# A change to a kernel

A Trainium2 kernel in raw Bass. Each change is traced through the code before it is run; then its result is given, and at the end why.

## The inputs

From the reference program:

~~~python
D_MODEL = 1024
BATCH = 1
SEQ = 128
DEPTH = 2
DEC_BATCH = 1
DEC_SEQ = 128
PAST_LEN = 128
GRID_W = 64
NA_HEADS = 8
NA_HEAD_DIM = 64
NA_WIDTH = NA_HEADS * NA_HEAD_DIM
NA_WIN_ROWS_MAX = 8
NA_WIN_COLS = 16
NA_QBLOCK_COLS = NA_WIN_COLS
NA_KBAND_COLS = 2 * NA_WIN_COLS
ROPE_BASE = 10000.0
CTX_QBLOCK = 128
SSM_HEADS = 8
SSM_HEAD_DIM = 64
SSM_INNER = SSM_HEADS * SSM_HEAD_DIM
SSM_GROUPS = 2
SSM_STATE = 64
SSM_CONV = 3
SSM_CONV_DIM = SSM_INNER + 2 * SSM_GROUPS * SSM_STATE
SSM_CHUNK = 128
GMLP_GROUPS = 4
GMLP_WIDTH = 512
GMLP_CHUNK = 128
GMLP_GROUP_DIM = GMLP_WIDTH // GMLP_GROUPS
N_BRANCHES = 3
MOE_GROUPS = 4
MOE_EXPERTS_PER_GROUP = 8
MOE_EXPERTS = MOE_GROUPS * MOE_EXPERTS_PER_GROUP
MOE_TOP_K = 2
MOE_D_FF = 256
DEEPNORM_ALPHA = (2 * DEPTH) ** 0.25
DEEPNORM_BETA = (8 * DEPTH) ** -0.25
LN_EPS = 1e-5
RMS_EPS = 1e-5
OFF_Q = 0
OFF_K = OFF_Q + NA_WIDTH
OFF_V = OFF_K + NA_WIDTH
OFF_Z = OFF_V + NA_WIDTH
OFF_XBC = OFF_Z + SSM_INNER
~~~

The reference program's inputs, by name, type and shape:

~~~text
x_prompt: float32 [1, 128, 1024]
x_sample: float32 [1, 128, 1024]
cache_k: float32 [1, 2, 8, 128, 64]
cache_v: float32 [1, 2, 8, 128, 64]
state_ssm: float32 [1, 2, 2, 8, 64, 64]
c: float32 [1, 1024]
c_ctx: float32 [1024]
w_ada: float32 [2, 1024, 6144]
b_ada: float32 [2, 6144]
w_in: float32 [2, 1024, 6928]
na_rpb: float32 [2, 8, 15, 31]
ssm_conv_w: float32 [2, 3, 768]
ssm_conv_b: float32 [2, 768]
ssm_a_log: float32 [2, 2, 8]
ssm_dt_bias: float32 [2, 2, 8]
ssm_d: float32 [2, 8]
ssm_norm_g: float32 [2, 512]
gmlp_ln_g: float32 [2, 512]
gmlp_ln_b: float32 [2, 512]
gmlp_ws: float32 [2, 4, 128, 128]
gmlp_bs: float32 [2, 4, 128]
w_branch: float32 [2, 3, 512, 1024]
w_o: float32 [2, 1024, 1024]
ln_g: float32 [2, 2, 1024]
ln_b: float32 [2, 2, 1024]
moe_w_coarse: float32 [2, 1024, 4]
moe_w_fine: float32 [2, 1024, 32]
moe_w1: float32 [2, 32, 1024, 256]
moe_w3: float32 [2, 32, 1024, 256]
moe_w2: float32 [2, 32, 256, 1024]
~~~

## The kernel

This version passes the check below. Parts that the changes do not touch are left out, as marked.

~~~python
from contextlib import ExitStack
import numpy as np
import concourse.bass as bass
from concourse import mybir
F32 = mybir.dt.float32
F32R = mybir.dt.float32r
BF16 = mybir.dt.bfloat16
I32 = mybir.dt.int32
ALU = mybir.AluOpType
ACT = mybir.ActivationFunctionType
X = mybir.AxisListType.X
P = 128
D = 1024
DC = D // P
L = 2
ALPHA = (2 * L) ** 0.25
EPS = 1e-5
TINY = 1e-30
BIG = 1e30
GRID_W = 64
WIN = 16
HEADS = 8
HD = 64
NW = HEADS * HD
BC = NW // P
RPB_R, RPB_C = 15, 31
N_ADA = 6
E = 32
EG, EPG = 4, 8
FF = 256
HALF = NW
OFF = dict(q=0, k=512, v=1024, z=1536, xbc=2048, tail=2560, u=2832, gv=3344, gate=3856)
TAIL = 272
SLOTS = 4
PIECE = 2048
GATES = [[("gate", b, n, h) for n in range(2) for h in range(2)] for b in range(3)]
BRANCH = [[("branch", b, n) for n in range(2)] for b in range(3)]
ADA = [("ada", s, c) for s in range(N_ADA) for c in range(4)]
SMALL_AT = 3
PIECES = (ADA[:4 * SMALL_AT] + [("ws",)] + ADA[4 * SMALL_AT:]
          + [(w, h) for w in ("q", "k", "v", "z", "xbc", "tail", "u", "gv") for h in range(2)]
          + GATES[0] + BRANCH[0] + GATES[2] + GATES[1] + BRANCH[2] + BRANCH[1]
          + [("wo", c) for c in range(4)] + [("router",)])
MOE0 = len(PIECES)
ORDER = (0, 2, 1)
FILL = [(w, h) for w in ("z", "xbc", "tail", "u", "gv") for h in range(2)] + GATES[0][:2]
SCAN_FILL = GATES[2][1:] + GATES[1]
RAW = 1 + PIECES.index(ADA[-1])
PARTS = 3
SPLIT = PIECES[RAW:]
BODY = [("up", 0, 0), ("up", 0, 1)]
for _e in range(1, EPG):
    BODY += [("up", _e, 0), ("up", _e, 1), ("down", _e - 1)]
BODY += [("down", EPG - 1)]
assert MOE0 % SLOTS == 0 and len(BODY) % SLOTS == 0 and len(SPLIT) % PARTS == 0 and len(BODY) % PARTS == 0
ROUNDS = 2
def incs(piece):
    return 32 if piece[0] == "up" else 16
def slot_count(pieces, k):
    return sum(incs(pieces[i]) for i in range(k % SLOTS, k + 1, SLOTS))
LOAD_A = [slot_count(PIECES, k) for k in range(MOE0)]
LOAD_B = [slot_count(BODY, k) for k in range(len(BODY))]
FULL_A = LOAD_A[-SLOTS:]
FULL_B = LOAD_B[-SLOTS:]
assert len(set(FULL_A)) == 1
WIDTH = [{"tail": 4 * TAIL, "router": DC * 36}.get(p[0], PIECE) for p in SPLIT]
class Loop:
    def __init__(self, a, b):
        self.a, self.b, self.layer = a, b, a + ROUNDS * EG * b
    def mixer(self, l, n):
        return l * self.layer + n
    def moe(self, l, rnd, g, n):
        return l * self.layer + g * self.b + (self.a + rnd * EG * self.b + n)
    def after(self, l, n):
        return l * self.layer + (ROUNDS * EG * self.b + n)
N_LOAD = [Loop(FULL_A[i], FULL_B[i]) for i in range(SLOTS)]
N_SLOT = Loop(MOE0 // SLOTS, len(BODY) // SLOTS)
N_PART = Loop(len(SPLIT) // PARTS, len(BODY) // PARTS)
N_E = Loop(0, EPG)
N_G = Loop(0, 1)
# ... lines 81 to 83 left out
    def odd(name):
        plan.append((name, side[0]))
        side[0] = 4 + (side[0] - 3) % 4
    main = [0]
    def even(name):
        plan.append((name, main[0]))
        main[0] = (main[0] + 1) % 4
# ... lines 91 to 103 left out
    def gates(b):
        for h in range(2):
            for s in range(2):
                even(f"gate{b}{h}{s}")
    def branch(b):
        for s in range(2):
            odd(f"yT{b}{s}") if b == 0 else plan.append((f"yT{b}{s}", (6, 4)[b - 1] + s))
        for n in range(2):
            for s in range(2):
                even(f"br{b}{n}{s}")
# ... lines 114 to 170 left out
PLAN = make_plan()
USE = {}
# ... lines 173 to 176 left out
LOOP_USES = [0, 0, 0, 0, 2, 1, 2 + EPG, 2 + EPG]
AFTER = [sum(1 for n, b in PLAN if b == i and n.startswith("g2_")) for i in range(8)]
N_BANK = [Loop(a, b) for a, b in zip(_uses, LOOP_USES)]
SUM_BANK, UP_BANK, TURN_BANK = 4, 6, 7
CONST = dict(ident=128, upto=128, since=128, after=128, before=128, window=128, cos=64, sin=64, rev4=4, rev8=8, iota=128)
def const_array():
# ... lines 183 to 200 left out
    out["rev4"] = np.tile(4.0 - np.arange(4), (P, 1))
    out["rev8"] = np.tile(8.0 - np.arange(8), (P, 1))
    out["iota"] = np.tile(np.arange(128.0), (P, 1))
    return np.concatenate([np.asarray(out[n], np.float32) for n in CONST], 1)
def bc(ap, axis, n):
    a = ap.unsqueeze(axis)
    shape = list(a.shape)
    shape[axis] = n
    return a.to_broadcast(shape)
def hybrid_backbone(nc, A, O):
    with ExitStack() as ctx:
        def sb(name, shape):
            return ctx.enter_context(nc.sbuf_tensor(name, shape, F32))
        def sem(name):
            return ctx.enter_context(nc.semaphore(name))
        bank = [ctx.enter_context(nc.psum_tensor(f"bank{i}", [P, 512], F32)) for i in range(8)]
        raw = sb("raw", [P, SLOTS, PIECE])
        wh = [ctx.enter_context(nc.sbuf_tensor(f"wh{i}", [P, PIECE], F32R)) for i in range(PARTS)]
        wl = [ctx.enter_context(nc.sbuf_tensor(f"wl{i}", [P, PIECE], F32R)) for i in range(PARTS)]
        cst = sb("cst", [P, sum(CONST.values())])
        x = sb("x", [P, 2, D])
        hTh = ctx.enter_context(nc.sbuf_tensor("hTh", [P, DC, 2 * P], F32R))
        hTl = ctx.enter_context(nc.sbuf_tensor("hTl", [P, DC, 2 * P], F32R))
# ... lines 224 to 253 left out
        need = ctx.enter_context(nc.sbuf_tensor("need", [1, 1], I32))
        def region(name, kb, *tensors):
            start = (nc.sbuf_base + 31) // 32 * 32
            sb(name, [P, kb * 256])
            assert start + kb * 1024 == nc.sbuf_base
            return [nc.alloc_sbuf_tensor_at(n, shape, dt, offset=start + o * 1024) for n, shape, dt, o in tensors]
# ... lines 260 to 283 left out
        qT, kT, cTk, S, pT, yTh, yTl, W, eb, ctS, cbm, lnrow = region(
            "turned", 14,
            ("qT", [HD, 4, P], F32, 0), ("kT", [HD, 4, P], F32, 2), ("cTk", [HD, 4, P], F32, 4),
            ("S", [P, 4, 2 * P], F32, 6),
            ("pT", [P, 2, 4, P], F32, 10),
            ("yTh", [P, BC, 2 * P], F32R, 0), ("yTl", [P, BC, 2 * P], F32R, 4),
# ... lines 290 to 300 left out
        bias_rows = nc.dram_tensor("bias_rows", (L, P, HEADS, P), F32).ap()
# ... lines 302 to 306 left out
        slot_full = [sem(f"slot_full{i}") for i in range(SLOTS)]
# ... lines 308 to 311 left out
        full = [sem(f"full{i}") for i in range(8)]
# ... lines 313 to 355 left out
        st_ready = sem("st_ready")
        seg_in = sem("seg_in")
        seg_exp = sem("seg_exp")
        eb_exp = sem("eb_exp")
        W_ready = sem("W_ready")
        ct_done = sem("ct_done")
        y_sem = sem("y_sem")
        var_ready = sem("var_ready")
        root_done = sem("root_done")
        hT_full = sem("hT_full")
        hT_high = sem("hT_high")
        rt_in = sem("rt_in")
        rt_exp = sem("rt_exp")
        zero_ready = sem("zero_ready")
        x2_ready = sem("x2_ready")
        onehot_ready = sem("onehot_ready")
        need_ready = sem("need_ready")
        sel_ready = sem("sel_ready")
        selT_ready = sem("selT_ready")
        xg_act = sem("xg_act")
        xg_dve = sem("xg_dve")
        sil_done = sem("sil_done")
        hid_ready = sem("hid_ready")
        hidT_high = sem("hidT_high")
        hidT_low = sem("hidT_low")
        yg_high = sem("yg_high")
        yg_low = sem("yg_low")
        out_stored = sem("out_stored")
        pe_waited = sem("pe_waited")
        pool_waited = sem("pool_waited")
        sp_waited = sem("sp_waited")
        act_waited = sem("act_waited")
        dve_waited = sem("dve_waited")
        block = ctx.enter_context(nc.Block())
        def lay(ap, l):
            return ap[bass.ds(l, 1)].squeeze(0)
        def bank_full(eng, l, name):
            b, n, after = USE[name]
            eng.wait_ge(full[b], N_BANK[b].after(l, n + 1) if after else N_BANK[b].mixer(l, n + 1))
            return bank[b]
        def bank_free(eng, l, name):
            b, n, after = USE[name]
            eng.wait_ge(free[b], N_BANK[b].after(l, n + 1) if after else N_BANK[b].mixer(l, n + 1))
            return bank[b]
        def fills(ins, name):
            ins.then_inc(full[USE[name][0]], 1)
        def frees(ins, name):
            ins.then_inc(free[USE[name][0]], 1)
        def loop_uses(b, l, rnd, g, n):
            return N_BANK[b].moe(l, rnd, g, n + 1 - AFTER[b])
        class Tally:
            def __init__(self, eng):
                self.eng, self.sems, self.counts = eng, [], []
                self.times = 1
            def count(self, sem, n):
                for i, s in enumerate(self.sems):
                    if s is sem:
                        self.counts[i] += n * self.times
                        return
                self.sems.append(sem)
                self.counts.append(n * self.times)
            def __call__(self, ins, sem, n=1):
                ins.then_inc(sem, n)
                self.count(sem, n)
            def skip(self):
                for s, n in zip(self.sems, self.counts):
                    self.eng.sem_inc(s, n)
        def rounds(eng, waited, l, one_round, before_skip):
            eng.sem_inc(waited, 1)
            one_round(Tally(eng), 0)
            eng.wait_ge(need_ready, l + 1)
            eng.sem_inc(waited, 1)
            more = eng.value_load(need[0:1, 0:1], min_val=0, max_val=1)
            tally = Tally(eng)
            with eng.If(more > 0):
                one_round(tally, 1)
            with eng.Else():
                before_skip()
                tally.skip()
        def groups(eng, start, body):
            def one_round(tally, rnd):
                start(tally, rnd, 0)
                tally.times = EG - 1
                with eng.Fori(0, EG - 1) as g:
                    body(tally, rnd, g, True)
                tally.times = 1
                body(tally, rnd, EG - 1, False)
            return one_round
        @block.sync
        def _(sp):
            def source(l, piece):
                kind = piece[0]
                if kind == "ada":
                    s, c = piece[1:]
                    w = lay(A["w_ada"], l).rearrange("(p c) n -> p c n", c=DC)
                    return w[:, 2 * c:2 * c + 2, s * D:(s + 1) * D]
                if kind == "ws":
                    return lay(A["gmlp_ws"], l).rearrange("g i j -> i g j")
                w = lay(A["w_in"], l).rearrange("(p c) n -> p c n", c=DC)
                if kind in OFF and kind != "gate":
                    n = TAIL if kind == "tail" else 512
                    return w[:, 4 * piece[1]:4 * piece[1] + 4, OFF[kind]:OFF[kind] + n]
                if kind == "gate":
                    o = OFF["gate"] + piece[1] * D + piece[2] * 512
                    return w[:, 4 * piece[3]:4 * piece[3] + 4, o:o + 512]
                if kind == "branch":
                    n = piece[2]
                    return lay(A["w_branch"], l)[piece[1]].rearrange("(p c) n -> p c n", c=BC)[:, :, n * 512:(n + 1) * 512]
                if kind == "wo":
                    w = lay(A["w_o"], l).rearrange("(p c) n -> p c n", c=DC)
                    return w[:, 2 * piece[1]:2 * piece[1] + 2, :]
                return lay(A["router"], l).rearrange("(p c) n -> p c n", c=DC)
            sp.dma_start(cst[:, :], A["consts"]).then_inc(once, 16)
            sp.dma_start(x[:, 0, :], A["x_prompt"][0]).then_inc(once, 16)
            sp.dma_start(x[:, 1, :], A["x_sample"][0]).then_inc(once, 16)
            sp.dma_start(cs[:, 0, :], A["c_ctx"].rearrange("(p c) -> p c", c=DC)).then_inc(once, 16)
            sp.dma_start(cs[:, 1, :], A["c"][0].rearrange("(p c) -> p c", c=DC)).then_inc(once, 16)
            with sp.Fori(0, L) as l:
                for i, piece in enumerate(PIECES):
                    src = source(l, piece)
                    n = src.shape[1] * src.shape[2]
                    dst = raw[:, i % SLOTS, 0:n].rearrange("p (c n) -> p c n", n=src.shape[2])
                    sp.wait_ge(slot_free[i % SLOTS], N_SLOT.mixer(l, i // SLOTS + 1))
                    sp.dma_start(dst, src).then_inc(slot_full[i % SLOTS], 16)
                def load_round(tally, rnd):
                    tally.times = EG
                    with sp.Fori(0, EG) as g:
                        load_group(tally, rnd, g)
                def load_group(tally, rnd, g):
                    for i, (kind, e, *h) in enumerate(BODY):
                        s = i % SLOTS
                        sp.wait_ge(slot_free[s], N_SLOT.moe(l, rnd, g, i // SLOTS + 1))
                        if kind == "up":
                            for n, w in enumerate(("moe_w1", "moe_w3")):
                                src = lay(A[w], l)[bass.ds(g * EPG + e, 1)].squeeze(0).rearrange("(p c) f -> p (c f)", c=DC)
                                tally(sp.dma_start(raw[:, s, n * 1024:(n + 1) * 1024],
                                                   src[:, h[0] * 1024:(h[0] + 1) * 1024]), slot_full[s], 16)
                        else:
                            src = lay(A["moe_w2"], l)[bass.ds(g * EPG + e, 1)].squeeze(0)
                            tally(sp.dma_start(raw[:, s, :], src.rearrange("(p c) n -> p (c n)", c=2)), slot_full[s], 16)
                def loads_used():
                    for s in range(SLOTS):
                        sp.wait_ge(slot_free[s], N_SLOT.moe(l, 1, 0, 1))
                    sp.sem_inc(sp_waited, 1)
                rounds(sp, sp_waited, l, load_round, loads_used)
            sp.wait_ge(x_ready, 4 * L + 1)
            sp.dma_start(O["y_prompt"][0], x[:, 0, :]).then_inc(out_stored, 16)
            sp.wait_ge(x_ready, 4 * L + 2)
            sp.dma_start(O["y_sample"][0], x[:, 1, :]).then_inc(out_stored, 16)
            sp.wait_ge(out_stored, 32)
        N_PARAM = 11
        @block.gpsimd
        def _(pool):
            pool.sem_inc(stores_done, 1)
            for n in range(L):
                for qr in range(2):
                    for kr in range(2):
                        src = bass.AP(tensor=A["na_rpb"].tensor,
                                      offset=n * HEADS * RPB_R * RPB_C + (kr - qr + 7) * RPB_C + WIN - 1,
                                      ap=[[RPB_R * RPB_C, HEADS], [-1, GRID_W], [1, GRID_W]])
                        pool.dma_start(bias_rows[n, qr * GRID_W:(qr + 1) * GRID_W, :, kr * GRID_W:(kr + 1) * GRID_W].rearrange("q h k -> h q k"),
                                       src).then_inc(bias_laid, 16)
            pool.wait_ge(bias_laid, 16 * 4 * L)
            with pool.Fori(0, L) as l:
                pool.wait_ge(ln_used, 2 * l + 1)
                pool.sem_inc(pool_waited, 1)
                pool.dma_start(bada[:, :, :], lay(A["b_ada"], l).rearrange("(s p c) -> p s c", s=N_ADA, c=DC)).then_inc(params, 16)
                pool.dma_start(rows_in[:, :], lay(A["chan_rows"], l)).then_inc(params, 16)
                pool.dma_start(hrow[:, :], lay(A["head_rows"], l).partition_broadcast(P)).then_inc(params, 16)
                pool.dma_start(rows3[:, :, :], lay(A["rows3"], l).partition_broadcast(P)).then_inc(params, 16)
                pool.dma_start(kctx[:, :, :], lay(A["cache_k"][0], l).rearrange("h t d -> t h d")).then_inc(params, 16)
                pool.dma_start(vctx[:, :, :], lay(A["cache_v"][0], l).rearrange("h t d -> t h d")).then_inc(params, 16)
                for r in range(2):
                    for g in range(2):
                        pool.dma_start(h0_in[:, r, :, g, :],
                                       lay(A["state_ssm"][0], l)[r, 4 * g:4 * g + 4].rearrange("j p n -> p j n")).then_inc(params, 16)
                pool.dma_start(bias[:, :, :], bias_rows[bass.ds(l, 1)].squeeze(0)).then_inc(params, 16)
                pool.wait_ge(qk_dve, 3 * l + 2)
                pool.sem_inc(pool_waited, 1)
                pool.dma_start(lay(O["new_k"][0], l).rearrange("h t d -> t h d"),
                               k[:, 0, :].rearrange("t (h d) -> t h d", h=HEADS)).then_inc(stored, 16)
                pool.wait_ge(qv_act, 3 * l + 2)
                pool.sem_inc(pool_waited, 1)
                pool.dma_start(lay(O["new_v"][0], l).rearrange("h t d -> t h d"),
                               v[:, 0, :].rearrange("t (h d) -> t h d", h=HEADS)).then_inc(stored, 16)
                pool.wait_ge(stored, l * 48 + 32)
# ... lines 542 to 547 left out
                pool.sem_inc(pool_waited, 1)
                pool.dma_start(lnrow[:, :, :], lay(A["ln_rows"], l)[0].partition_broadcast(P)).then_inc(lnload, 16)
                pool.wait_ge(ln_used, 2 * l + 2)
                pool.sem_inc(pool_waited, 1)
                pool.dma_start(lnrow[:, :, :], lay(A["ln_rows"], l)[1].partition_broadcast(P)).then_inc(lnload, 16)
                pool.wait_ge(stored, l * 48 + 48)
                pool.sem_inc(stores_done, 1)
            pool.wait_ge(stored, 16 * 3 * L)
        UNITS = [(s, g) for s in range(2) for g in range(2)]
        QKT = [2, 4, 7, 10]
        @block.tensor
        def _(pe):
            ident = C["ident"]
            owed = []
            def behind(ins):
                if owed:
                    ins.then_inc(owed.pop(), 1)
                assert not owed
                return ins
            def mm(*args, **kw):
                return behind(nc.tensor.matmul(*args, **kw))
            def turn(*args):
                return behind(nc.tensor.transpose(*args))
            def raw_piece(l, key):
                i = PIECES.index(key)
                pe.wait_ge(slot_full[i % SLOTS], N_LOAD[i % SLOTS].mixer(l, LOAD_A[i]))
                return raw[:, i % SLOTS, :]
            def release_raw(key):
                owed.append(slot_free[PIECES.index(key) % SLOTS])
            def parts(l, key, width):
                i = SPLIT.index(key)
                pe.wait_ge(part_low[i % PARTS], N_PART.mixer(l, i // PARTS + 1))
                n = min(PIECE // width, DC) * width
                return [w[i % PARTS][:, 0:n].rearrange("p (c n) -> p c n", n=width) for w in (wh, wl)]
            def release(key):
                owed.append(part_free[SPLIT.index(key) % PARTS])
            def mm3(out, a, b, start, stop):
                mm(out, a[0], b[0], start=start, stop=False, skip_group_check=True)
                mm(out, a[0], b[1], start=False, stop=False, skip_group_check=True)
                return mm(out, a[1], b[0], start=False, stop=stop, skip_group_check=True)
            def tokens(c, s):
                return [t[:, c, s * P:(s + 1) * P] for t in (hTh, hTl)]
            def turn4(l, name, chunks, rows=P, width=P):
                b = bank_free(pe, l, name)
                if rows != P or width != P:
                    pe.sem_inc(pe_waited, 1)
                for i, c in enumerate(chunks):
                    ins = turn(b[0:width, i * rows:(i + 1) * rows], c, ident[0:rows, 0:rows])
                fills(ins, name)
            def turn_x(l, which):
                for s in range(2):
                    pe.wait_ge(x_ready, 4 * l + 2 * (which == "x2T") + s + 1)
                    xv = x[:, s, :].rearrange("t (p c) -> t c p", c=DC)
                    for h in range(2):
                        turn4(l, f"{which}{s}{h}", [xv[:, 4 * h + i, :] for i in range(4)])
            def project_half(l, key, h, names):
                w = parts(l, key, 512)
                for s in range(2):
                    if key == ("q", 0) and s:
                        pe.wait_ge(hT_ready, 4 * l + 2)
                    t = bank_free(pe, l, names[s]) if h == 0 else bank[USE[names[s]][0]]
                    for c in range(4):
                        ins = mm3(t[:, :], tokens(4 * h + c, s), [i[:, c, :] for i in w], h == 0 and c == 0, h == 1 and c == 3)
                    if h == 1:
                        fills(ins, names[s])
                release(key)
            def simple(l, w):
                for h in range(2):
                    project_half(l, (w, h), h, [f"{w}0", f"{w}1"])
            def gate_part(l, b, n, h):
                project_half(l, ("gate", b, n, h), h, [f"gate{b}{n}0", f"gate{b}{n}1"])
# ... lines 619 to 638 left out
            def branch_rows(l, b, rows):
                pe.wait_ge(y_ready[b], l + 1)
                for s in range(2):
                    yv = rows[:, s, :].rearrange("t (p c) -> t c p", c=BC)
                    turn4(l, f"yT{b}{s}", [yv[:, c, :] for c in range(BC)])
            def branch(l, b):
                for n in range(2):
                    w = parts(l, ("branch", b, n), 512)
                    for s in range(2):
                        if n == 0:
                            pe.wait_ge(turned_low, l * 10 + 2 * ORDER.index(b) + s + 1)
                        t = bank_free(pe, l, f"br{b}{n}{s}")
                        for c in range(BC):
                            ins = mm3(t[:, :], [p[:, c, s * P:(s + 1) * P] for p in (yTh, yTl)], [p[:, c, :] for p in w],
                                      c == 0, c == BC - 1)
                        fills(ins, f"br{b}{n}{s}")
                    release(("branch", b, n))
            def residual_rows(l, sec, which):
                for s in range(2):
                    for h in range(2):
                        t = bank_free(pe, l, f"{which}{s}{h}")
                        for i in range(4):
                            g = mod[:, sec, 4 * h + i, s:s + 1]
                            ins = mm(t[:, i * P:(i + 1) * P], g.to_broadcast([P, P]), ident, start=True, stop=True)
                        fills(ins, f"{which}{s}{h}")
# ... lines 664 to 667 left out
            with pe.Fori(0, L) as l:
# ... lines 669 to 712 left out
                def fill(key):
                    if key[0] == "gate":
                        gate_part(l, *key[1:])
                    elif key[0] == "xbc":
                        channels(l, key, key[1], ("xbc0", "xbc1"), 512, ((0, 128), (256, 384)))
                    elif key[0] == "tail":
                        channels(l, key, key[1], ("xbc2",), TAIL, ((0, 128),), extra="dt")
                    else:
                        project_half(l, key, key[1], [f"{key[0]}0", f"{key[0]}1"])
# ... lines 722 to 861 left out
                release(("router",))
                def turn_back(which, src):
                    for s in range(2):
                        for h in range(2):
                            turn4(l, f"{which}{s}{h}", [src[:, 4 * h + i, s * P:(s + 1) * P].bitcast(F32) for i in range(4)])
# ... lines 867 to 880 left out
                def loop_free(rnd, g, b, n):
                    pe.wait_ge(free[b], loop_uses(b, l, rnd, g, n))
                def gather(tally, rnd, g, j):
                    if j == 0:
                        pe.wait_ge(sel_ready, N_G.moe(l, rnd, g, 1))
                    b, src, h = ((UP_BANK, x2h, 0), (TURN_BANK, x2h, 1), (UP_BANK, x2l, 0), (TURN_BANK, x2l, 1))[j]
                    loop_free(rnd, g, b, j // 2)
                    for i in range(4):
                        for s in range(2):
                            a = src[:, s, (4 * h + i) * P:(4 * h + i + 1) * P]
                            ins = mm(bank[b][:, i * P:(i + 1) * P], a, selg[:, s, :], start=s == 0, stop=s == 1)
                    tally(ins, full[b])
                def turn_selection(tally, rnd, g):
                    loop_free(rnd, g, SUM_BANK, 0)
                    for s in range(2):
                        turn(bank[SUM_BANK][:, s * P:(s + 1) * P], selg[:, s, :].bitcast(F32), ident)
                    for s in range(2):
                        ins = mm(bank[SUM_BANK][:, 256:256 + EPG], selg[:, s, :].bitcast(F32), gsel[:, s, :], start=s == 0, stop=s == 1)
                    tally(ins, full[SUM_BANK])
                def start(tally, rnd, g):
                    for j in range(4):
                        gather(tally, rnd, g, j)
                    turn_selection(tally, rnd, g)
                def body(tally, rnd, g, prepare):
                    pe.wait_ge(xg_act, N_G.moe(l, rnd, g, 1) * 2)
                    pe.wait_ge(xg_dve, N_G.moe(l, rnd, g, 1) * 2)
                    def body_parts(key):
                        i = BODY.index(key)
                        pe.wait_ge(part_low[i % PARTS], N_PART.moe(l, rnd, g, i // PARTS + 1))
                        return [w[i % PARTS] for w in (wh, wl)]
                    def hand_back(key):
                        freed = part_free[BODY.index(key) % PARTS]
                        owed.append(freed)
                        tally.count(freed, 1)
                    def up(e):
                        loop_free(rnd, g, UP_BANK, 2 + e)
                        o = bank[UP_BANK][:, :].rearrange("p (w f) -> p w f", w=2)
                        for h in range(2):
                            w = [p[:, :].rearrange("p (w c f) -> p c w f", w=2, c=4) for p in body_parts(("up", e, h))]
                            for c in range(4):
                                ins = mm3(o, [p[:, 4 * h + c, :] for p in (xgh, xgl)], [p[:, c] for p in w],
                                          h == 0 and c == 0, h == 1 and c == 3)
                            if h == 0:
                                hand_back(("up", e, 0))
                        tally(ins, full[UP_BANK])
                        hand_back(("up", e, 1))
                    def turn_hidden(e):
                        loop_free(rnd, g, TURN_BANK, 2 + e)
                        pe.wait_ge(hid_ready, N_E.moe(l, rnd, g, e + 1))
                        hv = hid[:, :].rearrange("t (p c) -> t c p", c=2)
                        for c in range(2):
                            ins = turn(bank[TURN_BANK][:, c * P:(c + 1) * P], hv[:, c, :], ident)
                        tally(ins, full[TURN_BANK])
                    def down(e):
                        w = [p[:, :].rearrange("p (c n) -> p c n", c=2) for p in body_parts(("down", e))]
                        pe.wait_ge(hidT_low, N_E.moe(l, rnd, g, e + 1))
                        for n in range(2):
                            if e == 0:
                                loop_free(rnd, g, SUM_BANK + n, 1 - n)
                            for c in range(2):
                                ins = mm3(bank[SUM_BANK + n][:, :], [p[:, c, :] for p in (hTTh, hTTl)],
                                          [p[:, c, n * 512:(n + 1) * 512] for p in w], e == 0 and c == 0, e == EPG - 1 and c == 1)
                            if e == EPG - 1:
                                tally(ins, full[SUM_BANK + n])
                        hand_back(("down", e))
                    up(0)
                    turn_hidden(0)
                    for e in range(1, EPG):
                        up(e)
                        down(e - 1)
                        turn_hidden(e)
                    if prepare:
                        gather(tally, rnd, g + 1, 0)
                    down(EPG - 1)
                    if prepare:
                        gather(tally, rnd, g + 1, 1)
                        gather(tally, rnd, g + 1, 2)
                    pe.wait_ge(selT_ready, N_G.moe(l, rnd, g, 1))
                    for n in range(2):
                        pe.wait_ge(yg_low, N_G.moe(l, rnd, g, 0) * 2 + (n + 1))
                        for s in range(2):
                            for yg in (ygh, ygl):
                                mm(bank[2 * s + n][:, :], selT[:, s, :], yg[:, n * 512:(n + 1) * 512], start=False, stop=False,
                                   skip_group_check=True)
                    if prepare:
# ... lines 966 to 968 left out
                for s in range(2):
                    for h in range(2):
                        ins = mm(bank[2 * s + h][:, 0:2], zeros[:, 0:P], zeros[:, 0:2], start=False, stop=True, skip_group_check=True)
                        fills(ins, f"moe{s}{h}")
                residual_rows(l, 5, "g2_")
        @block.scalar
        def _(act):
            A_ = nc.scalar.activation
            act.wait_ge(once, 80)
            A_(tmp[:, 0:16].rearrange("p (s c) -> p s c", s=2), cs[:, :, :], ACT.Silu).then_inc(c_exp, 1)
            with act.Fori(0, L) as l:
                def convert_to(i):
                    while cut[0] <= i:
                        j = cut[0]
                        r, c = (RAW + j) % SLOTS, j % PARTS
                        n = min(PIECE, WIDTH[j])
                        act.wait_ge(slot_full[r], N_LOAD[r].mixer(l, LOAD_A[RAW + j]))
                        act.wait_ge(part_free[c], N_PART.mixer(l, j // PARTS + 1))
                        A_(wh[c][:, 0:n], raw[:, r, 0:n], ACT.Copy).then_inc(part_high[c], 1)
                        cut[0] += 1
                def ahead(key):
                    convert_to(min(SPLIT.index(key) + PARTS - 1, len(SPLIT) - 1))
# ... lines 991 to 1007 left out
                def take(name, dst, func, done, width=512, shape=None):
                    t = bank_full(act, l, name)
                    src = t[:, 0:width] if shape is None else shape(t)
                    frees(A_(dst, src, func), name)
                    if done is not None:
                        act.drain().then_inc(done, 1)
                def square_root(n):
                    act.wait_ge(var_ready, 4 * l + n + 1)
                    A_(root[:, :], root[:, :], ACT.Sqrt).then_inc(root_done, 1)
# ... lines 1017 to 1032 left out
                def gate_take(b, n):
                    dst = gate1 if b == 1 else gate
                    if b == 2 and n == 0:
                        act.wait_ge(merge_done, 3 * l + 1)
                    if b == 1 and n == 0:
                        act.wait_ge(kv_stored, l + 1)
                    for s in range(2):
                        name = f"gate{b}{n}{s}"
                        t = bank_full(act, l, name)
                        frees(A_(dst[:, s, n * 512:(n + 1) * 512], t[:, :], ACT.Sigmoid), name)
                        act.drain().then_inc(gate_ready, 1)
                def branch_turned(b):
                    if b:
                        bank_full(act, l, f"br{ORDER[ORDER.index(b) - 1]}11")
                    for s in range(2):
                        t = bank_full(act, l, f"yT{b}{s}")
                        A_(yTh[:, :, s * P:(s + 1) * P], t[:, :].rearrange("p (c t) -> p c t", c=BC),
                           ACT.Copy).then_inc(turned_high, 1)
# ... lines 1051 to 1134 left out
                for n in range(2):
                    act.wait_ge(rt_in, 2 * l + n + 1)
                    w = rtr[:, :, 0:4] if n == 0 else rtr[:, :, 40:41]
                    A_(w, w, ACT.Exp).then_inc(rt_exp, 1)
                    if n == 0:
# ... lines 1140 to 1145 left out
                def convert(tally, rnd, g, j):
                    r, c = j % SLOTS, j % PARTS
                    act.wait_ge(slot_full[r], N_LOAD[r].moe(l, rnd, g, LOAD_B[j]))
                    act.wait_ge(part_free[c], N_PART.moe(l, rnd, g, j // PARTS + 1))
                    tally(A_(wh[c][:, :], raw[:, r, :], ACT.Copy), part_high[c])
                def gathered(tally, rnd, g, h):
                    b = (UP_BANK, TURN_BANK)[h]
                    act.wait_ge(full[b], loop_uses(b, l, rnd, g, 0))
                    tally(A_(xgh[:, 4 * h:4 * h + 4, :], bank[b][:, :].rearrange("p (c t) -> p c t", c=4), ACT.Copy), free[b])
                    tally(act.drain(), xg_act)
                def start(tally, rnd, g):
                    convert(tally, rnd, g, 0)
                    for h in range(2):
                        gathered(tally, rnd, g, h)
                    convert(tally, rnd, g, 1)
                    convert(tally, rnd, g, 2)
                def body(tally, rnd, g, prepare):
                    def piece(j):
                        if j < len(BODY):
                            convert(tally, rnd, g, j)
                        elif prepare:
                            convert(tally, rnd, g + 1, j - len(BODY))
                    for e in range(EPG):
                        act.wait_ge(full[UP_BANK], loop_uses(UP_BANK, l, rnd, g, 2 + e))
                        act.wait_ge(free[UP_BANK], loop_uses(UP_BANK, l, rnd, g, 2 + e))
                        tally(A_(sil[:, :], bank[UP_BANK][:, 0:FF], ACT.Silu), sil_done)
                        piece(3 * e + 3)
                        act.wait_ge(full[TURN_BANK], loop_uses(TURN_BANK, l, rnd, g, 2 + e))
                        tally(A_(hTTh[:, :, :], bank[TURN_BANK][:, 0:FF].rearrange("p (c t) -> p c t", c=2), ACT.Copy), hidT_high)
                        if e < EPG - 1:
                            piece(3 * e + 4)
                            piece(3 * e + 5)
                    if prepare:
                        gathered(tally, rnd, g + 1, 0)
                    piece(len(BODY) + 1)
                    for n in range(2):
                        b = SUM_BANK + n
                        act.wait_ge(full[b], loop_uses(b, l, rnd, g, 1 - n))
                        tally(A_(ygh[:, n * 512:(n + 1) * 512], bank[b][:, :], ACT.Copy), yg_high)
                    piece(len(BODY) + 2)
                    if prepare:
                        gathered(tally, rnd, g + 1, 1)
                for s in range(2):
                    for h in range(2):
                        name = f"x2l{s}{h}"
# ... lines 1191 to 1196 left out
        def _(dve):
            V = nc.vector
            drain = dve.drain
            def tt(o, a, b, op):
                return V.tensor_tensor(o, a, b, op)
# ... lines 1202 to 1208 left out
            def inverse_root(l, n, var):
                V.tensor_scalar(root[:, :], var, EPS, None, ALU.add)
                drain().then_inc(var_ready, 1)
                dve.wait_ge(root_done, 4 * l + n + 1)
                V.reciprocal(root[:, :], root[:, :])
                drain()
            def row_stats(t, s, width):
                for i in range(width // 512):
                    V.bn_stats(stats[:, s, 6 * i:6 * i + 6], t[:, s, i * 512:(i + 1) * 512])
# ... lines 1218 to 1232 left out
            with dve.Fori(0, L) as l:
                def convert_to(i):
                    while cut[0] <= i:
                        j = cut[0]
                        r, c = (RAW + j) % SLOTS, j % PARTS
                        n = min(PIECE, WIDTH[j])
                        dve.wait_ge(part_high[c], N_PART.mixer(l, j // PARTS + 1))
                        low = wh[c][:, n:2 * n] if SPLIT[j][0] == "router" else wl[c][:, 0:n]
                        tt(low, raw[:, r, 0:n], wh[c][:, 0:n].bitcast(F32), ALU.subtract).then_inc(part_low[c], 1)
                        drain().then_inc(slot_free[r], 1)
                        cut[0] += 1
                def ahead(key):
                    convert_to(min(SPLIT.index(key) + PARTS - 1, len(SPLIT) - 1))
# ... lines 1246 to 1260 left out
                def turned(b, name, high, low):
                    t = bank_full(dve, l, name)
                    dve.wait_ge(turned_high, l * 10 + b + 1)
                    frees(tt(low, t[:, :].rearrange("p (c t) -> p c t", c=4), high.bitcast(F32), ALU.subtract), name)
                    drain().then_inc(turned_low, 1)
                def branch_turned(b):
                    for s in range(2):
                        cols_ = slice(s * P, (s + 1) * P)
                        turned(2 * ORDER.index(b) + s, f"yT{b}{s}", yTh[:, :, cols_], yTl[:, :, cols_])
                def residual_rows(which):
                    for s in range(2):
                        for h in range(2):
                            t = bank_full(dve, l, f"{which}{s}{h}")
                            gs = gate[:, s, :].rearrange("t (p c) -> t c p", c=DC)[:, 4 * h:4 * h + 4, :]
                            frees(V.tensor_copy(gs, t[:, :].rearrange("t (c p) -> t c p", c=4)), f"{which}{s}{h}")
                    drain()
                def residual(out, n):
                    dve.wait_ge(lnload, (2 * l + n + 1) * 16)
                    for s in range(2):
                        for h in range(2):
                            t = bank_full(dve, l, f"{out}{s}{h}")
                            frees(tt(tmp[:, h * 512:(h + 1) * 512], t[:, :], gate[:, s, h * 512:(h + 1) * 512], ALU.mult), f"{out}{s}{h}")
                        drain()
                        V.scalar_tensor_tensor(out=x[:, s, :], in0=x[:, s, :], scalar=ALPHA, in1=tmp[:, :], op0=ALU.mult, op1=ALU.add)
                        drain()
                        row_stats(x, s, D)
                    layer_norm(l, 2 + n, x, D, lnrow[:, 0, :], lnrow[:, 1, :], x_ready)
# ... lines 1288 to 1344 left out
                def step_in():
                    t = bank_full(dve, l, "dt")
                    frees(tt(dtx[:, 0], t[:, 0:32].rearrange("p (s h) -> p s h", s=2), bc(hrow[:, 0:16], 1, 2), ALU.add), "dt")
                    drain()
                    V.scalar_tensor_tensor(out=dtx[:, 1], in0=dtx[:, 0], scalar=-1.0, in1=dtx[:, 0], op0=ALU.mult, op1=ALU.max)
                    drain().then_inc(dt_in, 1)
                def gv_norm():
                    dve.wait_ge(gelu_v, 2 * l + 2)
                    for s in range(2):
                        row_stats(gv, s, NW)
                    layer_norm(l, 0, gv, NW, rows3[:, 0, :], rows3[:, 1, :])
                    drain().then_inc(gvn, 1)
# ... lines 1357 to 1374 left out
                def filled(n):
                    if n == 3:
                        convolve(0)
                        convolve(1)
                    if n == 5:
                        convolve(2)
                        step_in()
                    if n == 10:
                        steps()
# ... lines 1384 to 1462 left out
                def cb_of(s):
                    for g in range(2):
                        t = bank_full(dve, l, f"cb{s}{g}")
                        frees(V.tensor_copy(cbraw[:, s, g, :], t[:, 0:P]), f"cb{s}{g}")
# ... lines 1467 to 1563 left out
                def r_(a, b):
                    return rtr[:, :, a:b]
# ... lines 1566 to 1570 left out
                def first(a, n, rev, m):
                    tt(r_(a, a + n), r_(a, a + n), bc(C[rev], 1, 2), ALU.mult)
                    drain()
                    V.tensor_reduce(r_(m, m + 1), r_(a, a + n), X, ALU.max)
                    drain()
                    tt(r_(a, a + n), r_(a, a + n), r_(m, m + 1).to_broadcast([P, 2, n]), ALU.is_equal)
                    drain()
# ... lines 1578 to 1627 left out
                def convert(tally, rnd, g, j):
                    r, c = j % SLOTS, j % PARTS
                    dve.wait_ge(part_high[c], N_PART.moe(l, rnd, g, j // PARTS + 1))
                    tally(tt(wl[c][:, :], raw[:, r, :], wh[c][:, :].bitcast(F32), ALU.subtract), part_low[c])
                    tally(drain(), slot_free[r])
                def select(tally, rnd, g):
                    for s in range(2):
                        V.tensor_scalar(selg[:, s, :], C["iota"], place[:, s, rnd:rnd + 1], rtr[:, s, bass.ds(g + 8, 1)],
                                        ALU.is_equal, ALU.mult)
                    V.tensor_copy(gsel[:, :, :], gates[:, :, bass.ds(g * EPG, EPG)])
                    tally(drain(), sel_ready)
                def gathered(tally, rnd, g):
                    for h, b in enumerate((UP_BANK, TURN_BANK)):
                        dve.wait_ge(full[b], loop_uses(b, l, rnd, g, 1))
                        tally(V.tensor_copy(xgl[:, 4 * h:4 * h + 4, :], bank[b][:, :].rearrange("p (c t) -> p c t", c=4)), free[b])
                        tally(drain(), xg_dve)
                    dve.wait_ge(full[SUM_BANK], loop_uses(SUM_BANK, l, rnd, g, 0))
                    V.tensor_copy(gg[:, :], bank[SUM_BANK][:, 256:256 + EPG])
                    tally(V.tensor_copy(selT[:, :, :], bank[SUM_BANK][:, 0:256].rearrange("p (s t) -> p s t", s=2)), free[SUM_BANK])
                    tally(drain(), selT_ready)
                def start(tally, rnd, g):
                    select(tally, rnd, g)
                    convert(tally, rnd, g, 0)
                    gathered(tally, rnd, g)
                    convert(tally, rnd, g, 1)
                    convert(tally, rnd, g, 2)
                def body(tally, rnd, g, prepare):
                    def piece(j):
                        if j < len(BODY):
                            convert(tally, rnd, g, j)
                        elif prepare:
                            convert(tally, rnd, g + 1, j - len(BODY))
                    for e in range(EPG):
                        dve.wait_ge(full[UP_BANK], loop_uses(UP_BANK, l, rnd, g, 2 + e))
                        dve.wait_ge(sil_done, N_E.moe(l, rnd, g, e + 1))
                        if e:
                            dve.wait_ge(full[TURN_BANK], loop_uses(TURN_BANK, l, rnd, g, 1 + e))
                        tally(V.scalar_tensor_tensor(out=hid[:, :], in0=bank[UP_BANK][:, FF:2 * FF], scalar=gg[:, e:e + 1],
                                                     in1=sil[:, :], op0=ALU.mult, op1=ALU.mult), free[UP_BANK])
                        tally(drain(), hid_ready)
                        piece(3 * e + 3)
                        dve.wait_ge(full[TURN_BANK], loop_uses(TURN_BANK, l, rnd, g, 2 + e))
                        dve.wait_ge(hidT_high, N_E.moe(l, rnd, g, e + 1))
                        tally(tt(hTTl[:, :, :], bank[TURN_BANK][:, 0:FF].rearrange("p (c t) -> p c t", c=2),
                                 hTTh[:, :, :].bitcast(F32), ALU.subtract), free[TURN_BANK])
# ... lines 1673 to 1679 left out
                    for n in range(2):
                        b = SUM_BANK + n
                        dve.wait_ge(full[b], loop_uses(b, l, rnd, g, 1 - n))
                        dve.wait_ge(yg_high, N_G.moe(l, rnd, g, 0) * 2 + (n + 1))
                        tally(tt(ygl[:, n * 512:(n + 1) * 512], bank[b][:, :],
                                 ygh[:, n * 512:(n + 1) * 512].bitcast(F32), ALU.subtract), free[b])
# ... lines 1686 to 1694 left out
_SHAPES = dict(y_prompt=(1, P, D), y_sample=(1, P, D), new_k=(1, L, HEADS, P, HD), new_v=(1, L, HEADS, P, HD),
               new_state=(1, L, 2, HEADS, HD, HD))
def kernel(**inputs):
# ... lines 1698 to 1709 left out
    arrays, ins, outs = {}, {}, {}
    for name, w in a.items():
        arrays[f"in_{name}"] = w
        ins[name] = nc.dram_tensor(f"in_{name}", w.shape, _mybir.dt.from_np(w.dtype), kind="ExternalInput").ap()
    for name, shape in _SHAPES.items():
        outs[name] = nc.dram_tensor(f"out_{name}", shape, F32, kind="ExternalOutput").ap()
# ... lines 1716 to 1719 left out
~~~

## The check

Each version is built for the chip and then run in the instruction-level simulator with its race detector on. The run must end, and the outputs must be finite and agree with the reference within bounds. A version can fail by a data race, a semaphore race, a deadlock, NaN or inf, wrong values, a read of memory that it has not written, or a refusal by the build. The simulator fills memory that was never written with NaN and refuses most reads of bytes that still belong to an earlier tile. The race detector takes semaphore waits and drains, with what follows from them, as order. Queue order serves between TensorE's matmuls and transposes, except in the row-tile case below; on another engine it does not order a compute instruction's write after an earlier compute instruction's read, whatever the distance. It also counts as data races, when nothing orders them, two engines on one PSUM bank and 32-partition quadrant, reads included; two matmuls from different row tiles of one tiling mode into one bank and quadrant; and two Pool instructions in which different Q7 cores both read or both write the same 16 partitions, the cores being counted from each operand's start partition. A wait on an engine's compute instruction covers its earlier compute instructions. Most reads of SBUF or PSUM bytes last written under another tensor's name are refused, padding included.

## Change 1, to the kernel above

~~~diff
--- before.py
+++ after.py
@@ -55,7 +55,7 @@
 assert MOE0 % SLOTS == 0 and len(BODY) % SLOTS == 0 and len(SPLIT) % PARTS == 0 and len(BODY) % PARTS == 0
 ROUNDS = 2
 def incs(piece):
-    return 32 if piece[0] == "up" else 16
+    return 16
 def slot_count(pieces, k):
     return sum(incs(pieces[i]) for i in range(k % SLOTS, k + 1, SLOTS))
 LOAD_A = [slot_count(PIECES, k) for k in range(MOE0)]
@@ -486,10 +486,8 @@
                         s = i % SLOTS
                         sp.wait_ge(slot_free[s], N_SLOT.moe(l, rnd, g, i // SLOTS + 1))
                         if kind == "up":
-                            for n, w in enumerate(("moe_w1", "moe_w3")):
-                                src = lay(A[w], l)[bass.ds(g * EPG + e, 1)].squeeze(0).rearrange("(p c) f -> p (c f)", c=DC)
-                                tally(sp.dma_start(raw[:, s, n * 1024:(n + 1) * 1024],
-                                                   src[:, h[0] * 1024:(h[0] + 1) * 1024]), slot_full[s], 16)
+                            src = lay(A[("moe_w1", "moe_w3")[h[0]]], l)[bass.ds(g * EPG + e, 1)].squeeze(0)
+                            tally(sp.dma_start(raw[:, s, :], src.rearrange("(p c) f -> p (c f)", c=DC)), slot_full[s], 16)
                         else:
                             src = lay(A["moe_w2"], l)[bass.ds(g * EPG + e, 1)].squeeze(0)
                             tally(sp.dma_start(raw[:, s, :], src.rearrange("(p c) n -> p (c n)", c=2)), slot_full[s], 16)
@@ -914,12 +912,11 @@
                         tally.count(freed, 1)
                     def up(e):
                         loop_free(rnd, g, UP_BANK, 2 + e)
-                        o = bank[UP_BANK][:, :].rearrange("p (w f) -> p w f", w=2)
                         for h in range(2):
-                            w = [p[:, :].rearrange("p (w c f) -> p c w f", w=2, c=4) for p in body_parts(("up", e, h))]
-                            for c in range(4):
-                                ins = mm3(o, [p[:, 4 * h + c, :] for p in (xgh, xgl)], [p[:, c] for p in w],
-                                          h == 0 and c == 0, h == 1 and c == 3)
+                            o = bank[UP_BANK][:, h * FF:(h + 1) * FF]
+                            w = [p[:, :].rearrange("p (c f) -> p c f", c=DC) for p in body_parts(("up", e, h))]
+                            for c in range(DC):
+                                ins = mm3(o, [p[:, c, :] for p in (xgh, xgl)], [p[:, c] for p in w], c == 0, c == DC - 1)
                             if h == 0:
                                 hand_back(("up", e, 0))
                         tally(ins, full[UP_BANK])
~~~

### Trace

1. The diff in order.
 - Hunk 1: `incs` returns 16 for every piece. It feeds `slot_count`, `LOAD_A`, `LOAD_B`, `FULL_A`, `FULL_B`, `N_LOAD`, hence every wait on `slot_full[0..3]`.
 - Hunk 2: the SP loader for an "up" piece issues one DMA of a whole `moe_w1` (h=0) or `moe_w3` (h=1) expert matrix into `raw[:, s, :]`, in place of two DMAs of half matrices.
 - Hunk 3: `up(e)` on the PE writes `bank[UP_BANK]` (bank 6) as two column halves, one accumulation group each, over all `DC` = 8 chunks, with `xgh`, `xgl`, `wh`, `wl`.

2. Semaphore arithmetic for `slot_full`. `BODY` holds 2 + 7*3 + 1 = 24 pieces, so each of the 4 slots receives 6 pieces per group. With 16 each, `FULL_B` = [96, 96, 96, 96]. The loader issues one `tally(sp.dma_start(...), slot_full[s], 16)` for either kind, so slot 0 gains 16 for pieces 0, 4, 8, 12, 16, 20: 96 per group. First trip: `LOAD_B[0]` = 16. Middle: `LOAD_B[13]` (slot 1, pieces 1, 5, 9, 13) = 64. Last: `LOAD_B[23]` (slot 3, sixth piece) = 96. `act.wait_ge(slot_full[r], N_LOAD[r].moe(l, rnd, g, LOAD_B[j]))` adds `g * 96` and the mixer's share, and those are the increments made. Increments and waits agree.

3. Does the mixer side shift? No key in `PIECES` has the kind "up" (the MLP keys are "u" and "gv"), so `LOAD_A` was already 16 per piece and is unchanged; `assert len(set(FULL_A)) == 1` holds because `MOE0 % SLOTS == 0`. The layer stride is `a + 2 * 4 * 96` for each slot. In the second round `tally.times = EG` gives counts of 16*4 per issued line, 6 lines per slot, 384; `tally.skip` adds 384 when the round is skipped. Two rounds give 768 = 8*96, the stride in `Loop`. Both branches land on the same value.

4. Can a partial count satisfy a wait? The Trainium skill's DMA page warns that two DMAs in flight on one semaphore can fill each other's count. Here a slot's next DMA waits `slot_free[s]` at `N_SLOT.moe(l, rnd, g, i // SLOTS + 1)`, and `slot_free` comes from DVE's `tally(drain(), slot_free[r])` after its subtract, which itself waited `part_high` from ACT's copy, which waited the full 16 of the former load. So one DMA per slot is in flight. Formerly two were, under a count of 32; the new form only narrows this.

5. The DMA's shapes. `lay(A["moe_w1"], l)[bass.ds(g * EPG + e, 1)].squeeze(0)` is [1024, 256]; "(p c) f -> p (c f)" with c=8 gives [128, 2048]. The destination `raw[:, s, :]` is [128, 2048]. Sizes match, F32 on both sides, no cast, 8 KiB contiguous per partition. In `for i, (kind, e, *h)`, `h` is a one-element list of a Python int, so `("moe_w1", "moe_w3")[h[0]]` resolves at build time. The tuple's names are those the earlier loop used. All 2048 columns are written before ACT's `A_(wh[c][:, :], raw[:, r, :], ACT.Copy)` reads them, and DVE's `wl` subtract covers the same range. Nothing is left unwritten.

6. Layout seen by the PE. Element f of chunk c lies at column c*256+f of the piece, and "p (c f) -> p c f" with c=8 gives [128, 8, 256]. `p[:, c]` is [128, 256], row p being d = 8p + c. Formerly, half h, chunk c of `w1` paired with `xgh[:, 4*h + c]`, also d = 8p + (4h+c). The new pairing `xgh[:, c]` with chunk c is the same. First (c=0), middle (c=4, columns 1024:1280) and last (c=7, columns 1792:2048) stay in range. Are all eight `xgh` chunks ready during h=0, where formerly only four were used? `body` starts with waits on `xg_act` and `xg_dve` at twice the group count, which covers both halves of ACT's and DVE's gathers. Ready.

7. Output region. `o` is `bank[UP_BANK][:, 0:256]` for h=0, `[:, 256:512]` for h=1. Each is 1 KiB inside one 2 KiB bank, [128, 256] against a stationary operand [128, 128] and a moving [128, 256]; both F32R. Legal for a single bank. Consumers: ACT's Silu reads `[:, 0:FF]`, which is the `w1` product; DVE's `in0=bank[UP_BANK][:, FF:2 * FF]` is the `w3` product. The roles of the two halves are kept.

8. Written bits: does the second group's start wreck the first? `mm3` passes `start` only to its first matmul. For h=1, c=0 that start clears the bits over the whole bank on all four quadrants, columns 0:256 included. The PSUM page of the Trainium skill states that this clears bits and not data, and the danger is a later matmul without start onto the cleared columns. Group h=0 ends at c=7 with stop before h=1 begins; matmuls run in program order on the PE, so no later matmul of expert e touches columns 0:256. Within h=1, c=0's two follow-on matmuls find bits set on 256:512 and add. The next expert's h=0 starts afresh. The sums survive, with chunk order 0..7 unchanged per column.

9. Releases. At h=0, `hand_back(("up", e, 0))` puts one semaphore in `owed`; the first matmul of h=1 pops it, after `body_parts(("up", e, 1))` has waited. That matmul follows all 24 reads of the first part, and PE completion is in order, so `part_free` is raised safely. `owed` holds one item at each pop. `ins` after the loop is the last matmul of h=1, and `tally(ins, full[UP_BANK])` counts once per expert, as `N_BANK[6]` expects. Does the wait for the second part deadlock? Three part slots exist and conversion order over `BODY` is unchanged, so the second part needs nothing that up(e) holds. It cannot stall on this.

10. Bank conflict during the longer h=1 phase? `loop_free(rnd, g, UP_BANK, 2 + e)` still precedes the first write. ACT and DVE wait `full[UP_BANK]`, raised only at the end of h=1, so neither reads columns 0:256 while the PE writes 256:512. The bank is quiet for them.

11. Weighing. Counts, layout, coverage, release order and PSUM groups each agree on the printed lines; buffer sizes did not grow. Part of `body` is left out, but the hunks do not depend on it in the printed lines. The riskiest new access is the second start in bank 6 over finished columns 0:256; it closes on the h=0 group being complete with `c == DC - 1` and on no later accumulation there before the next start. The forecast is a pass.

Verdict before the run: it passes the check (chance of passing: 95 in 100).

### Result

The version passed the check. It also gave the right result on a Trainium2 chip.

## Why change 1 passed

A near version failed with a data race:

~~~text
PsumBankConflict: PSUM bank conflict (core 0): Activation READ(bank6) and the earlier PE WRITE(bank6) both use PSUM bank 6, partitions 0-31, and nothing orders them: the earlier instruction is PE instruction #1647 and engine Activation is only synchronized with PE instructions through #1626.
Prior Instruction I-3257 :  PE Matmult out=[dt.float32@bank6_set+256:[[512, 128], [1, 256]]] in=[dt.float32r@wh1_set+1536:[[2048, 128], [1, 256]], dt.float32r@xgl_61_set+768:[[1024, 128], [1, 128]]] start_tensor_calc=False stop_tensor_calc=False tile_size=(128, 128) tile_position=(0, 0) 
[cut]
~~~

From that version to this one:

~~~diff
--- before.py
+++ after.py
@@ -375,5 +375,4 @@
         xg_act = sem("xg_act")
         xg_dve = sem("xg_dve")
-        gate_done = sem("gate_done")
         sil_done = sem("sil_done")
         hid_ready = sem("hid_ready")
@@ -920,5 +919,4 @@
                                 ins = mm3(o, [p[:, c, :] for p in (xgh, xgl)], [p[:, c] for p in w], c == 0, c == DC - 1)
                             if h == 0:
-                                tally(ins, gate_done)
                                 hand_back(("up", e, 0))
                         tally(ins, full[UP_BANK])
@@ -1166,5 +1164,5 @@
                             convert(tally, rnd, g + 1, j - len(BODY))
                     for e in range(EPG):
-                        act.wait_ge(gate_done, N_E.moe(l, rnd, g, e + 1))
+                        act.wait_ge(full[UP_BANK], loop_uses(UP_BANK, l, rnd, g, 2 + e))
                         act.wait_ge(free[UP_BANK], loop_uses(UP_BANK, l, rnd, g, 2 + e))
                         tally(A_(sil[:, :], bank[UP_BANK][:, 0:FF], ACT.Silu), sil_done)
~~~

The place most likely to break is bank 6, where expert `e` now has two matmul groups: `w1` in columns 0:256, then `w3` in 256:512. The first half is finished while the PE is still writing the second.

It holds because ACT's Silu waits `act.wait_ge(full[UP_BANK], loop_uses(UP_BANK, l, rnd, g, 2 + e))`, a count reached only with `tally(ins, full[UP_BANK])` on the last matmul of h=1 of expert `e`.

The near version raised `gate_done` after h=0 and had ACT wait for that. Each half has 8 chunks of 3 matmuls, 24 in all. The message has ACT synchronized through PE #1626. PE #1647 is 21 later: the third matmul of chunk 6. Its operands agree: `wh1` offset 1536 = 6*256, `xgl` offset 768 = 6*128, output at column 256. So #1626 is likely the last matmul of h=0.

The columns are disjoint, but the rule, from the check, the message and the Trainium skill's PSUM page, goes by bank and quadrant. That page measures such a collision as an error on the chip; the near version there is not run.

The second `start` clears written bits over the bank, not data, and the first group is complete by then.

The trace in hindsight. The forecast was right. Step 10 decided it: within `up(e)`, `full[UP_BANK]` is raised only at the end of h=1 (the gathers into bank 6 raise it too, as earlier uses in the count), so ACT and DVE stay out of the bank. Recounted: 6 pieces per slot at 16 give 96 per group, 384 per round and 768 per layer; `LOAD_B[13]` is 64; the first part is read by 24 matmuls. The pass in the simulator, and the right result on the chip, settle the doubt of step 8 about the second start clearing bits over finished columns. Step 11 ranked that start as the riskiest access, while the near version failed at the bank sharing that step 10 closed. The dtypes of `xgh` and `xgl` in step 7 are set on left-out lines; the message shows `xgl` as float32r. Step 11 noted that part of `body` is unseen.

To carry over. When one PSUM bank is split by columns into two matmul groups that finish at different times, check that every other engine's read of either half waits for the last matmul of the whole bank, or waits for its own half's last matmul while the PE waits for that read before its next matmul into the bank, and that no group on the same quadrants is still open when the next `start` clears the bits.
